# A change to a kernel

A Trainium2 kernel in raw Bass. Each change is traced through the code before it is run; then its result is given, and at the end why.

## The inputs

From the reference program:

~~~python
D_MODEL = 1024
BATCH = 1
SEQ = 512
DEPTH = 1
DEC_BATCH = 8
DEC_SEQ = 8
PAST_LEN = 4096
PAGE_SIZE = 128
D_MIX = D_MODEL
D_ATTN = D_MIX // 2
D_SSM = D_MIX - D_ATTN
HEAD_DIM = 64
N_HEADS = D_ATTN // HEAD_DIM
N_KV_HEADS = N_HEADS
ATTN_SCALE = HEAD_DIM ** -0.5
Q_BLOCK = 128
FORGET_BIAS_INIT = 3.0
SSM_GROUP = 16
N_SSM_GROUPS = D_SSM // SSM_GROUP
SSM_STATE = 64
DT_MIN = 1e-3
DT_MAX = 1e-1
N_EXPERTS = 64
TOP_K = 8
D_EXPERT = 256
D_SHARED = 256
ROUTE_SCALE = 2.5
ROUTER_BIAS_SCALE = 0.01
MOE_BLOCK = 128
RMS_EPS = 1e-6
IN_SPLITS = (D_ATTN, 2 * D_ATTN, 3 * D_ATTN, 3 * D_ATTN + N_HEADS)
D_IN = 3 * D_ATTN + N_HEADS + D_SSM
kernel_name = 'hymba_fox_s5_moe_step'
~~~

The reference program's inputs, by name, type and shape:

~~~text
x_prompt: float32 [1, 512, 1024]
x_sample: float32 [8, 8, 1024]
cache_k: float32 [1, 320, 128, 8, 64]
cache_v: float32 [1, 320, 128, 8, 64]
cache_logf: float32 [1, 320, 128, 8]
page_table: int32 [8, 32]
state_ssm_re: float32 [1, 8, 32, 64]
state_ssm_im: float32 [1, 8, 32, 64]
norm_mix_w: float32 [1, 1024]
w_in: float32 [1, 1024, 2056]
b_forget: float32 [1, 8]
q_norm_w: float32 [1, 64]
k_norm_w: float32 [1, 64]
lambda_re: float32 [1, 32, 64]
lambda_im: float32 [1, 32, 64]
log_dt: float32 [1, 32]
b_re: float32 [1, 32, 64, 16]
b_im: float32 [1, 32, 64, 16]
c_re: float32 [1, 32, 16, 64]
c_im: float32 [1, 32, 16, 64]
d_skip: float32 [1, 512]
w_glu: float32 [1, 512, 512]
b_glu: float32 [1, 512]
attn_out_norm_w: float32 [1, 512]
ssm_out_norm_w: float32 [1, 512]
w_out: float32 [1, 1024, 1024]
norm_ffn_w: float32 [1, 1024]
w_router: float32 [1, 1024, 64]
router_bias: float32 [1, 64]
w_gate_e: float32 [1, 64, 1024, 256]
w_up_e: float32 [1, 64, 1024, 256]
w_down_e: float32 [1, 64, 256, 1024]
w_gate_s: float32 [1, 1024, 256]
w_up_s: float32 [1, 1024, 256]
w_down_s: float32 [1, 256, 1024]
~~~

## The kernel

This version passes the check below. Parts that the changes do not touch are left out, as marked.

~~~python
import concourse.bass as bass
from concourse import mybir
from contextlib import ExitStack
import numpy as np
F32 = mybir.dt.float32
I32 = mybir.dt.int32
BF16 = mybir.dt.bfloat16
ALU = mybir.AluOpType
ACT = mybir.ActivationFunctionType
AX = mybir.AxisListType
P = 128
D = 1024
# ... lines 13 to 15 left out
T = SEQ + T_S
PT = SEQ // P
TT = PT + 1
KD = D // P
# ... lines 20 to 32 left out
NE = 64
TOPK = 8
# ... lines 35 to 53 left out
    sb = nc.alloc_sbuf_tensor
    m.ident = sb("ident", [P, P], F32)
    m.ones = sb("ones", [P, P], F32)
# ... lines 57 to 78 left out
def project(nc, a, o, m):
    sb, sem = nc.alloc_sbuf_tensor, m.sem
    m.columns = sb("columns", [P, 32], F32)
    m.kT = sb("kT", [P, HP, T], F32)
    m.qT = sb("qT", [P, HP, T], F32)
# ... lines 84 to 113 left out
    with (
        nc.sbuf_tensor("x_in", [P, TT, D], F32) as x_in,
        nc.sbuf_tensor("vec_rows", [32, P], F32) as vec_rows,
        nc.sbuf_tensor("w_in", [P, KD, D_IN], F32) as w_in,
# ... lines 118 to 123 left out
        nc.sbuf_tensor("fl", [P, 3, TT * NH], F32) as fl,
        nc.sbuf_tensor("page_col", [P, 2, 1], I32) as page_col,
        nc.sbuf_tensor("seq_after", [P, P], F32) as seq_after,
        nc.sbuf_tensor("after", [P, 2, NH], F32) as after,
        nc.sbuf_tensor("bias_part", [P, N_PART, 2, NH, PAGE], BF16) as bias_part,
        nc.psum_tensor("tr", [P, 2, 512], F32) as tr,
        nc.psum_tensor("pq", [P, 2, 512], F32) as pq,
        nc.psum_tensor("pv", [P, 512], F32) as pv,
        nc.psum_tensor("pf", [P, 512], F32) as pf,
        nc.psum_tensor("pu", [P, 2, 512], F32) as pu,
# ... lines 134 to 149 left out
        spare = m.mixT[:, :, :].rearrange("p a n -> p (a n)")
# ... lines 151 to 510 left out
GPS = NPG // GRP
N_GRP = DEC_B * GPS
ROWS = P
LAG = 2
RING = 3
ENG = mybir.EngineType
GB = 4
N_GB = NG // GB
def mixers(nc, a, o, m):
    sem = m.sem
# ... lines 521 to 544 left out
    m.w_gu = ring[:, :].rearrange("p (s g k n) -> p s g k n", g=2, k=KD, n=DE)
# ... lines 546 to 548 left out
    with ExitStack() as scope:
        sb = lambda *args: scope.enter_context(nc.sbuf_tensor(*args))
        ps = lambda *args: scope.enter_context(nc.psum_tensor(*args))
        flat = lambda x: x[:, :, :].rearrange("p a n -> p (a n)")
# ... lines 553 to 648 left out
        with nc.Block(no_gpsimd_drain=True) as block:
# ... lines 650 to 1224 left out
            def _(pe):
# ... lines 1226 to 1314 left out
                def e_block(b):
# ... lines 1316 to 1325 left out
                    for t in range(L - 1):
                        at = GC * (L - 1 - t)
# ... lines 1328 to 1443 left out
                            glu(c)
# ... lines 1445 to 1465 stand in the diff
    m.sums = nc.dram_tensor("sums_dram", (T * N_SUM, D), F32, kind="Internal").ap()
    psb = nc.alloc_sbuf_tensor
    m.xres = psb("xres", [P, TT, D], F32)
    m.pos = psb("pos", [P, TT, NE], F32)
    m.pick = psb("pick", [P, TT, NE, N_COL], mybir.dt.bfloat16)
# ... lines 1471 to 1486 stand in the diff
        m.w_dn_s = m.v[:, :, :].rearrange("p t n -> p (t n)")[:, 0:2 * D].rearrange("p (j n) -> p j n", j=2)
        w_router = sb("w_router", [P, KD, NE], F32)
        ffn_row = m.w_dn[:, 2, 0, :]
# ... lines 1490 to 1500 stand in the diff
        tok_i = sb("tok_r", [P, 3, TT], I32)
# ... lines 1502 to 1508 stand in the diff
        blk_no = sb("blk_no", [P, TAB // P], F32)
        n_hits = TAB // P * 2 * NE
# ... lines 1511 to 1517 stand in the diff
        hT = m.mixT
# ... lines 1519 to 1525 left out
        r_mm, score_done, mask_done, rank_mm, cum_done, exp_mm = (
# ... lines 1527 to 1532 stand in the diff
                for t in range(TT):
# ... lines 1534 to 1539 left out
                sp.dma_start(m.sums.rearrange("(r p) n -> p r n", p=P), zeros.unsqueeze(1).to_broadcast((P, N_SUM * T // P, D))).then_inc(cleared, 16)
# ... lines 1541 to 1544 left out
                sp.wait_ge(tr_mm, 2 * TT)
# ... lines 1546 to 1561 stand in the diff
                pool.memset(score[:, :, :], 1.0)
                pool.memset(zeros, 0.0)
                pool.iota(tok_i[:, 0, :], [[-P, TT]], base=T, channel_multiplier=-1)
                pool.iota(blk_no[:, :], [[P, TAB // P]], base=0, channel_multiplier=1, allow_small_or_imprecise_dtypes=True)
# ... lines 1566 to 1577 stand in the diff
                    act.activation(sq[k // 4][:, k % 4, :], m.mixT[:, k, :], ACT.Square).then_inc(sq_done, 1)
# ... lines 1579 to 1594 left out
                act.activation(score[0:T_S, PT, :], ps[0:T_S, 7, PT * NE:TT * NE], ACT.Sigmoid).then_inc(score_done, 1)
                for f in range(2):
                    act.wait_ge(gu_mm, f + 1)
                    b = 4 * f
                    act.activation(actT[:, f, 0:SEQ], ps[:, b, :], ACT.Silu)
                    act.activation(actT[:, f, SEQ:T], ps[:, b + 1, 0:T_S], ACT.Silu).then_inc(silu_done, 1)
            @block.vector
            def _(dve):
# ... lines 1603 to 1619 left out
                for t in range(TT):
                    n = rows(t)
                    for half in range(2):
                        x1 = m.xres[0:n, t, half * 512:(half + 1) * 512]
                        dve.wait_ge(o_mm, 2 * t + half + 1)
                        for i in range(2):
                            dve.drain()
                            at = slice(half * T_S, (half + 1) * T_S) if t == PT else slice(0, P)
# ... lines 1628 to 1639 left out
                    for half in range(2):
# ... lines 1641 to 1643 left out
                        tt(hT[:, 4 * half:4 * half + 4, cols(t)], ps[:, half, :].rearrange("p (k n) -> p k n", n=P)[:, :, 0:n], w, ALU.mult).then_inc(hT_done, 1)
# ... lines 1645 to 1653 left out
                dve.tensor_scalar(tok_f[:, 3, :], tok_f[:, 2, :], float(N_SUM), None, ALU.mult)
# ... lines 1655 to 1660 stand in the diff
                for t in range(TT):
# ... lines 1662 to 1666 left out
                tt(mask[:, :, :], rest[:, :, :], biased[:, :, :], ALU.is_lt).then_inc(mask_done, 1)
                dve.drain()
# ... lines 1669 to 1679 stand in the diff
                dve.drain()
# ... lines 1681 to 1683 left out
                run(r2, in2)
# ... lines 1685 to 1701 stand in the diff
                dve.tensor_copy(n_i[:, 2:3], r3[:, NE - 1:NE])
                dve.drain()
                ts(n_i[:, 3:4], n_i[:, 2:3], 2 * P - TRIPLE, None, ALU.bitwise_and)
                dve.drain()
# ... lines 1706 to 1783 stand in the diff
                dve.tensor_copy(tmp2, cnt_i[:, 1, :])
# ... lines 1785 to 1803 left out
                tt(actT[:, 0, SEQ:T], actT[:, 0, SEQ:T], ps[:, 1, 64:64 + T_S], ALU.mult).then_inc(act_done, 1)
# ... lines 1805 to 1808 left out
            def _(pe):
# ... lines 1810 to 1830 left out
                def ranks():
                    pe.wait_ge(mask_done, 1)
                    for t in range(TT + 1):
                        tiles = range(min(t + 1, TT))
                        for s in tiles:
# ... lines 1836 to 1841 stand in the diff
                        bank, at = ((7, c), (3, c - TAB // P), (6, c - 2 * TAB // P))[c // (TAB // P)]
                        last = pe.matmul(ps[0:1, bank, at * P:(at + 1) * P], entry[:, c:c + 1], m.ident[:, :], start=True, stop=True)
                    last.then_inc(exp_mm, 1)
                def shared(f, i, ks, part):
                    for k in ks:
                        w = w_gu_s[:, k, i * DE + f * P:i * DE + (f + 1) * P]
                        if part == 0:
                            last = pe.matmul(ps[:, 4 * f + 2 * i, :], w, hT[:, k, 0:SEQ], start=(k == 0), stop=(k == KD - 1))
                        else:
                            last = pe.matmul(ps[:, 4 * f + 1, i * 64:i * 64 + T_S], w, hT[:, k, SEQ:T], start=(k == 0), stop=(k == KD - 1))
                    return last
# ... lines 1853 to 1887 left out
                ranks()
# ... lines 1889 to 1897 stand in the diff
                shared(1, 1, range(KD), 1).then_inc(gu_mm, 1)
def experts(nc, a, o, m):
    sem = m.sem
    BF = mybir.dt.bfloat16
# ... lines 1902 to 1908 stand in the diff
        sums = [w_gu[:, t // 2, t % 2].rearrange("p k n -> p (k n)") for t in range(TT)]
# ... lines 1910 to 1920 left out
        ps_y = scope.enter_context(nc.psum_tensor("ps_y", [P, 2, 512], F32))
# ... lines 1922 to 1928 stand in the diff
        tr_mm, xT_act, xT_dve = sem("tr_mm_e"), sem("xT_act"), sem("xT_dve")
        gu_mm, silu_done, a_done, aT_mm, aT_done = (sem(x) for x in ("gu_mm", "silu_e", "a_done", "aT_mm", "aT_done"))
        dn_mm, y_act, y_dve, gate_done = (sem(x) for x in ("dn_mm_e", "y_act", "y_dve", "gate_e"))
# ... lines 1932 to 1934 left out
        def loops(eng):
            return registers(nc, eng, m.loop_tab, 3, 1, 2, MAX_LOOPS)[0]
# ... lines 1937 to 1960 stand in the diff
# ... lines 1961 to 1970 left out
            def _(pool):
                n_loops = loops(ENG.Pool)
                last_token, last_row = pool.to_reg(T - 1), pool.to_reg(T * N_SUM - 1)
                def gather(b, n_idx):
                    pool.wait_ge(idx_done, n_idx)
                    pool.sem_inc(pool_turns, 1)
# ... lines 1977 to 1983 left out
                def step_of(i, u):
                    gather(u, i * 2 + (u + 3))
                    pool.wait_ge(y_act, i * 2 + (u + 2))
                    pool.wait_ge(y_dve, i * 2 + (u + 2))
                    if u or not isinstance(i, int):
                        pool.wait_ge(scattered[1 - u], i * 16 + 16 * u)
                    pool.sem_inc(pool_turns, 1)
                    scatter(u)
# ... lines 1992 to 1997 left out
            def _(act):
                act.sem_inc(y_act, 1)
                n_loops = loops(ENG.Activation)
                def choices(n):
                    experts_of = registers(nc, ENG.Activation, m.exp_tab, n * QUAD, QUAD, 0, NE - 1)
# ... lines 2003 to 2007 left out
                def xT(b, tr):
                    act.wait_ge(tr_mm, tr)
# ... lines 2010 to 2019 stand in the diff
                    act.activation(ys[:, u, 0:512], ps_y[:, 0, :], ACT.Copy, scale=gate[:, u:u + 1]).then_inc(y_act, 1)
# ... lines 2021 to 2029 left out
            def _(dve):
                dve.sem_inc(y_dve, 1)
                n_loops = loops(ENG.DVE)
                def select(n):
                    experts_of = registers(nc, ENG.DVE, m.exp_tab, n * QUAD, QUAD, 0, NE - 1)
                    if not isinstance(n, int) or n:
                        dve.wait_ge(idx_mm, n)
                    for j in range(QUAD):
                        at = slice(j * BLK, (j + 1) * BLK)
# ... lines 2039 to 2041 left out
                def indices(b, n):
# ... lines 2043 to 2049 stand in the diff
                def destinations(u, step, turn):
                    dve.wait_ge(y_act, step + 1)
# ... lines 2052 to 2054 left out
                    dve.tensor_reduce(gate[:, u:u + 1], info[:, u, 4:N_COL], AX.X, ALU.add).then_inc(gate_done, 1)
# ... lines 2056 to 2072 left out
                def step_of(i, u, sums_at=None):
                    step = i * 2 + u
                    destinations(u, step, None if isinstance(i, int) else i * 16)
                    select(step + 2)
                    if sums_at is not None and sums_at > BEFORE + 2:
                        shared_sum(sums_at - 1)
                    dve.wait_ge(silu_done, step + 1)
                    dve.tensor_tensor(act_in[:, :], sil[:, :], ps_gu[:, DE:2 * DE], ALU.mult).then_inc(a_done, 1)
                    dve.wait_ge(aT_mm, step + 1)
                    dve.tensor_copy(aT[:, :, :].rearrange("p j n -> p (j n)"), ps_aT[:, 0:2 * P]).then_inc(aT_done, 1)
                    indices(u, step + 3)
# ... lines 2084 to 2090 stand in the diff
                    if sums_at is not None:
                        shared_sum(sums_at + 1)
# ... lines 2093 to 2100 left out
                for t in range(TT):
# ... lines 2102 to 2105 left out
                        dve.drain()
# ... lines 2107 to 2114 stand in the diff
                    if not isinstance(n, int) or n:
                        pe.wait_ge(idx_done, n)
                    for t in range(TT):
                        for j in range(QUAD):
                            at = slice(j * BLK, (j + 1) * BLK)
# ... lines 2120 to 2130 left out
                def shared(c):
                    t, half = PIECES[c]
                    if c:
                        pe.wait_ge(shared_added, c)
                    for j in range(2):
                        if t < PT:
                            last = pe.matmul(ps_sh[:, :], m.uT[:, j, cols(t)], m.w_dn_s[:, j, half * 512:(half + 1) * 512], start=(j == 0), stop=(j == 1))
                        else:
                            for half in range(2):
                                last = pe.matmul(ps_sh[half * T_S:(half + 1) * T_S, :], m.uT[:, j, cols(t)], m.w_dn_s[:, j, half * 512:(half + 1) * 512],
                                                 start=(j == 0), stop=(j == 1), skip_group_check=True, tile_position=(0, half * T_S))
                    last.then_inc(shared_mm, 1)
# ... lines 2143 to 2147 left out
                def step_of(step, turn, u, needed, lanes, shared_at=None):
# ... lines 2149 to 2155 stand in the diff
                        for at, place, tile in blocks:
                            last = pe.matmul(ps_gu[at, :].rearrange("p (g n) -> p g n", g=2), xgT[:, u, k, at],
                                             w_gu[:, place, :, k, :].rearrange("p s g n -> p (s g) n"),
                                             start=(k == 0), stop=(k == KD - 1), tile_position=tile)
                    last.then_inc(gu_mm, 1)
                    find(step + 2)
                    transposes(1 - u, turn, step + 1, (0,))
                    pe.wait_ge(a_done, step + 1)
                    for j in range(2):
                        last = pe.transpose(ps_aT[:, j * P:(j + 1) * P], act_in[:, j:DE:2], m.ident[:, :])
                    last.then_inc(aT_mm, 1)
                    transposes(1 - u, turn, step + 1, (1,))
# ... lines 2168 to 2173 stand in the diff
                            for at, place, tile in blocks:
                                last = pe.matmul(ps_y[at, n, :], aT[:, j, at],
                                                 w_dn[:, place, j, n * 512:(n + 1) * 512].rearrange("p s n -> p (s n)"),
                                                 start=(j == 0), stop=(j == 1), tile_position=tile)
                        last.then_inc(dn_mm, 1)
                    if shared_at is not None:
                        shared(shared_at + 1)
                def place(s):
                    return slice(s, s + 1)
                TWO = (((0, 2, place(0)), (2, 2, place(1))), ((0, 2, place(2)), (2, 2, place(3))))
# ... lines 2184 to 2206 stand in the diff
    def sem(name):
        m.sems.append(nc.alloc_semaphore(name))
        return m.sems[-1]
    m.sem = sem
# ... lines 2211 to 2234 left out
~~~

## The check

Each version is built for the chip and then run in the instruction-level simulator with its race detector on. The run must end, and the outputs must be finite and agree with the reference within bounds. A version can fail by a data race, a semaphore race, a deadlock, NaN or inf, wrong values, a read of memory that it has not written, or a refusal by the build. The simulator fills memory that was never written with NaN and refuses most reads of bytes that still belong to an earlier tile.

## Change 1, to the kernel above

~~~diff
--- before.py
+++ after.py
@@ -1445,21 +1445,24 @@
 BLK = 32
 QUAD = P // BLK
 PAIRED, TRIPLE = 4, 8
-MIN_TWO = 2 * PAIRED
-MAX_BLK = QUAD * (T * TOPK // P + NE) + 2 * MIN_TWO + 3 * TRIPLE + QUAD
+MIN_TWO, MIN_FOUR = 2 * PAIRED, 4
+MAX_BLK = QUAD * (T * TOPK // P + NE + 1) + 2 * MIN_TWO + 3 * TRIPLE
 TAB = 4 * P
 MAX_LOOPS = -(-MAX_BLK // (2 * QUAD))
+N_STEP = 2 * MAX_LOOPS + 4
 N_COL = 7
 assert (2 * MAX_LOOPS + 2) * QUAD <= TAB
 RING_W = 4
 N_SUM = 2
 def registers(nc, engine, table, at, n, low, high):
     return nc.values_load_multi_w_load_instructions(table[0:1, bass.ds(at, n)], engines=(engine,), min_val=low, max_val=high)[1]
-def load_gate_up(sp, a, m, e, s):
+def load_gate_up(sp, a, m, e, s, q):
     for i, name in enumerate(("w_gate_e", "w_up_e")):
-        sp.dma_start(m.w_gu[:, s, i, :, :], a[name][0, bass.ds(e, 1)].rearrange("e (p k) n -> p (e k) n", k=KD)).then_inc(m.w_in[s], 16)
-def load_down(sp, a, m, e, s):
-    sp.dma_start(m.w_dn[:, s, :, :], a["w_down_e"][0, bass.ds(e, 1)].rearrange("e (p j) n -> p (e j) n", j=2)).then_inc(m.w_in[s], 16)
+        sp.dma_start(m.w_gu[:, bass.ds(s, 1), i, :, :].rearrange("p s k n -> p (s k) n"),
+                     a[name][0, bass.ds(e, 1)].rearrange("e (p k) n -> p (e k) n", k=KD)).then_inc(m.gu_in[q % RING_W], 16)
+def load_down(sp, a, m, e, s, q):
+    sp.dma_start(m.w_dn[:, bass.ds(s, 1), :, :].rearrange("p s j n -> p (s j) n"),
+                 a["w_down_e"][0, bass.ds(e, 1)].rearrange("e (p j) n -> p (e j) n", j=2)).then_inc(m.dn_in[q % RING_W], 16)
 def mix_and_route(nc, a, o, m):
     sem = m.sem
     m.h_dram = nc.dram_tensor("h_dram", (T, D), F32, kind="Internal").ap()
@@ -1471,16 +1474,20 @@
     m.exp_tab = psb("exp_tab", [1, TAB], I32)
     m.use_tab = psb("use_tab", [1, TAB // QUAD, 2], I32)
     m.load_tab = psb("load_tab", [1, NE], I32)
+    m.slot_tab = psb("slot_tab", [1, NE], I32)
     m.free_tab = psb("free_tab", [1, NE], I32)
     m.loop_tab = psb("loop_tab", [1, 4], I32)
     m.w_dn = psb("w_dn", [P, RING_W, 2, D], F32)
     m.slots = psb("slots", [P, P], F32)
+    m.first_slots = psb("first_slots", [P, P], F32)
+    m.step_at = psb("step_at", [P, N_STEP], F32)
     m.none = psb("none", [P, 2], F32)
     m.sidx = psb("sidx", [P, 2, 1], I32)
     flat = lambda x: x[:, :, :].rearrange("p a n -> p (a n)")
     m.xg = flat(m.kT)[:, 0:2 * D].rearrange("p (b n) -> p b n", b=2)
     m.ys = flat(m.qT)[:, 0:2 * D].rearrange("p (b n) -> p b n", b=2)
-    m.w_in = [nc.alloc_semaphore(f"w_in_e{s}") for s in range(RING_W)]
+    m.gu_in = [nc.alloc_semaphore(f"gu_in_e{s}") for s in range(RING_W)]
+    m.dn_in = [nc.alloc_semaphore(f"dn_in_e{s}") for s in range(RING_W)]
     with ExitStack() as scope:
         sb = lambda *args: scope.enter_context(nc.sbuf_tensor(*args))
         w_out, w_gu_s = m.w_out, m.w_gu_s
@@ -1490,11 +1497,14 @@
         h_row, xn = m.w_dn[:, 0], m.w_dn[:, 1]
         st = sb("st_f", [P, 3, TT], F32)
         score = sb("score", [P, TT, NE], F32)
-        biased = sb("biased", [P, TT, NE], F32)
+        spare = flat(m.qT)
+        biased, rest = (spare[:, i * TT * NE:(i + 1) * TT * NE].rearrange("p (t e) -> p t e", e=NE) for i in range(2))
+        by_step = spare[:, 2 * TT * NE:2 * TT * NE + 7 * (N_STEP + QUAD)].rearrange("p (i n) -> p i n", i=7)
+        n_spare = 2 * TT * NE + 7 * (N_STEP + QUAD)
+        pool_rows = spare[:, n_spare:n_spare + 10 * NE].rearrange("p (i e) -> p i e", e=NE)
         top = sb("top", [P, TT, 8], F32)
         mask = sb("mask", [P, TT, NE], F32)
         gate = sb("gate", [P, TT, NE], F32)
-        rest = sb("rest", [P, TT, NE], F32)
         gsum = sb("gsum", [P, 2, TT], F32)
         part = m.v[:, :, :].rearrange("p t n -> p (t n)")[:, 2 * D:2 * D + TT * NE].rearrange("p (t e) -> p t e", e=NE)
         zeros = m.w_dn[:, 2, 1, :]
@@ -1502,7 +1512,11 @@
         tok_f = sb("tok_rf", [P, 4, TT], F32)
         cnt = m.t_two[:, :, :, :].rearrange("p j g x -> p (j g x)").rearrange("p (i e) -> p i e", e=NE)
         cnt_i = sb("cnt_i", [P, 2, NE], I32)
-        n_f = sb("n_f", [P, 12], F32)
+        n_f = sb("n_f", [P, 16], F32)
+        pool_f = sb("pool_f", [P, 6], F32)
+        step_i = sb("step_i", [P, 3, N_STEP + QUAD], I32)
+        pool_i = step_i[:, :, :].rearrange("p i n -> p (i n)")[:, 0:4 * NE].rearrange("p (i e) -> p i e", e=NE)
+        lane_f, lane_i = sb("lane_f", [P, 2, QUAD], F32), sb("lane_i", [P, QUAD], I32)
         n_i = sb("n_i", [P, 4], I32)
         loop_f = sb("loop_f", [1, 8], F32)
         exp_row = sb("exp_row", [P, NE], F32)
@@ -1511,7 +1525,7 @@
         hits = m.ssm_rows[:, 0:n_hits].rearrange("p (i a e) -> p i a e", i=TAB // P, a=2)
         found = m.ssm_rows[:, n_hits:n_hits + (2 * TAB // P + 2) * NE].rearrange("p (i e) -> p i e", e=NE)
         entry = sb("entry", [P, 2 * TAB // P + 2], F32)
-        free_i = sb("free_i", [1, NE], I32)
+        load_i = sb("load_i", [1, NE], I32)
         order_i = sb("order_i", [1, TAB // QUAD], I32)
         ps = scope.enter_context(nc.psum_tensor("ps_e8", [P, 8, 512], F32))
         sq = (m.kT, m.qT)
@@ -1527,6 +1541,15 @@
             sem(x) for x in ("r_mm", "score_done", "mask_done", "rank_mm", "cum_done", "exp_mm"))
         gu_mm, silu_done, act_done = (sem(x) for x in ("gus_mm", "silu_s", "act_s"))
         iota_done, tables_done, x_again, cleared = sem("iota_done"), sem("tables_done"), sem("x_again"), sem("cleared")
+        const_done, classes_done, keys_done, begun_mm, ranks_done, bits_done, steps_done, slots_done = (
+            sem(x) for x in ("const_r", "classes_done", "keys_done", "begun_mm", "ranks_done", "bits_done", "steps_done", "slots_done"))
+        (count, n_big, in2, r2, of2, in3, r3, of3, of4, r4, blocks, cum, pair, at4, hit, key) = (cnt[:, i, :] for i in range(16))
+        tmp, ord4, end4, end3, end2 = (biased[:, i, :] for i in range(5))
+        end, lanes4, order, first, tmp2, ord3 = in2, in3, count, n_big, cum, key
+        N2, S2, N3, S3, S4, A, S24, O3, B3, begun = (n_f[:, i:i + 1] for i in range(10))
+        n_of, half_less, odd, is_odd, step_a, step_b, step_c = (by_step[:, i, :] for i in range(7))
+        lane_of = lane_f[:, 1, :]
+        slot_row, load_row, free_row = (pool_rows[:, i, :] for i in range(3))
         with nc.Block(no_gpsimd_drain=True) as block:
             @block.sync
             def _(sp):
@@ -1546,16 +1569,14 @@
                 sp.wait_ge(h_out[0], 16 * 3)
                 sp.wait_ge(h_out[1], 16 * 2)
                 sp.wait_ge(tables_done, 1)
-                first = registers(nc, mybir.EngineType.SP, m.load_tab, 0, RING_W, 0, NE - 1)
-                for s in range(RING_W - 1):
-                    load_gate_up(sp, a, m, first[s], s)
-                    if s == 2:
-                        sp.wait_ge(cleared, 16)
-                    load_down(sp, a, m, first[s], s)
-                s = RING_W - 1
-                sp.wait_ge(gu_mm, 2)
-                load_gate_up(sp, a, m, first[s], s)
-                load_down(sp, a, m, first[s], s)
+                experts_of = registers(nc, ENG.SP, m.load_tab, 0, 2, 0, NE - 1)
+                slots_of = registers(nc, ENG.SP, m.slot_tab, 0, 2, 0, RING_W - 1)
+                sp.wait_ge(cleared, 16)
+                for q in range(2):
+                    if q:
+                        sp.wait_ge(gu_mm, 2)
+                    load_gate_up(sp, a, m, experts_of[q], slots_of[q], q)
+                    load_down(sp, a, m, experts_of[q], slots_of[q], q)
                 sp.wait_ge(ws_dn_in, 16)
             @block.gpsimd
             def _(pool):
@@ -1566,12 +1587,88 @@
                 pool.iota(exp_row[:, :], [[1, NE]], base=0, channel_multiplier=0, allow_small_or_imprecise_dtypes=True)
                 pool.drain()
                 pool.sem_inc(iota_done, 1)
-                pool.iota(m.slots[:, :], [[1, P]], base=0, channel_multiplier=0, allow_small_or_imprecise_dtypes=True)
+                for tile in (m.slots, m.first_slots):
+                    pool.iota(tile[:, :], [[1, P]], base=0, channel_multiplier=0, allow_small_or_imprecise_dtypes=True)
                 pool.memset(m.none[:, 0:1], float(T))
                 pool.memset(m.none[:, 1:2], float(T * N_SUM))
+                pool.iota(step_i[:, 0, 0:N_STEP], [[1, N_STEP]], base=0, channel_multiplier=0)
+                pool.iota(step_i[:, 0, N_STEP:], [[P, QUAD]], base=0, channel_multiplier=1)
                 pool.wait_ge(ms_mm, 1)
                 pool.memset(m.xg, 0.0)
                 pool.drain()
+                pool.sem_inc(const_done, 1)
+                tt, ts = pool.tensor_tensor, pool.tensor_scalar
+                A2, A4, S24_A, A_S2, minus_S4, S4_A = (pool_f[:, i:i + 1] for i in range(6))
+                of_pair, keep, rank, twos, fours, free = (pool_rows[:, i, :] for i in range(3, 9))
+                pool.wait_ge(classes_done, 1)
+                tt(twos, of2, r2, ALU.mult)
+                tt(fours, of4, r4, ALU.mult)
+                tt(rank, of3, r3, ALU.mult)
+                ts(pool_i[:, 1, :], r3, 3.0, -5.0, ALU.mult, ALU.add)
+                pool.drain()
+                tt(twos, twos, rank, ALU.add)
+                ts(fours, fours, -1.0, None, ALU.add)
+                pool.drain()
+                tt(pool_i[:, 0, :], twos, fours, ALU.add)
+                pool.drain()
+                pool.sem_inc(ranks_done, 1)
+                ts(A2, A, 2.0, None, ALU.mult)
+                tt(A4, A, S4, ALU.add)
+                tt(S24_A, S24, A, ALU.subtract)
+                tt(A_S2, A, S2, ALU.subtract)
+                ts(minus_S4, S4, -1.0, None, ALU.mult)
+                tt(S4_A, S4, A, ALU.subtract)
+                pool.drain()
+                ts(step_c, odd, S2, A_S2, ALU.mult, ALU.add)
+                ts(step_a, n_of, S24, minus_S4, ALU.is_lt, ALU.mult)
+                ts(step_b, n_of, A4, S24_A, ALU.is_lt, ALU.mult)
+                ts(is_odd, n_of, A2, None, ALU.is_lt)
+                pool.drain()
+                tt(step_c, step_c, half_less, ALU.add)
+                tt(step_a, step_a, step_b, ALU.add)
+                pool.drain()
+                tt(step_c, step_c, is_odd, ALU.mult)
+                tt(step_a, step_a, n_of, ALU.add)
+                pool.drain()
+                tt(step_a, step_a, step_c, ALU.add)
+                pool.drain()
+                ts(lane_of, step_a[:, N_STEP:], float(QUAD), None, ALU.mult)
+                ts(m.step_at[:, :], step_a[:, 0:N_STEP], float(P), None, ALU.mult)
+                pool.drain()
+                tt(lane_of, lane_of, lane_f[:, 0, :], ALU.add)
+                pool.drain()
+                pool.sem_inc(steps_done, 1)
+                ts(keep, pair, A, None, ALU.is_ge)
+                tt(of_pair, of2, pair, ALU.mult)
+                ts(fours, at4, -1.0, None, ALU.add)
+                ts(rank, pair, A, S4_A, ALU.is_gt, ALU.mult)
+                ts(slot_row, of4, 2.0, None, ALU.mult)
+                pool.drain()
+                tt(keep, keep, of2, ALU.mult)
+                tt(fours, fours, of4, ALU.mult)
+                tt(rank, rank, of2, ALU.mult)
+                pool.wait_ge(bits_done, 1)
+                tt(slot_row, slot_row, pool_i[:, 2, :], ALU.add)
+                ts(free, pool_i[:, 1, :], 0.0, S24, ALU.max, ALU.add)
+                pool.drain()
+                tt(keep, keep, of3, ALU.add)
+                tt(of_pair, of_pair, fours, ALU.add)
+                tt(free, free, of3, ALU.mult)
+                tt(rank, rank, of4, ALU.add)
+                pool.drain()
+                tt(keep, keep, pool_i[:, 3, :], ALU.mult)
+                ts(fours, of_pair, A, None, ALU.min)
+                tt(rank, rank, of_pair, ALU.add)
+                pool.drain()
+                tt(slot_row, slot_row, keep, ALU.add)
+                tt(free, free, fours, ALU.add)
+                pool.drain()
+                ts(load_row, slot_row, float(NE), None, ALU.mult)
+                tt(free_row, free, rank, ALU.add)
+                pool.drain()
+                tt(load_row, load_row, exp_row[:, :], ALU.add)
+                pool.drain()
+                pool.sem_inc(slots_done, 1)
             @block.scalar
             def _(act):
                 for k in range(8):
@@ -1655,6 +1752,21 @@
                 dve.drain()
                 for c in range(3):
                     dve.tensor_copy(m.pick[:, :, :, c], over_experts(tok_f[:, c, :]))
+                dve.wait_ge(const_done, 1)
+                dve.tensor_scalar(lane_i[:, :], step_i[:, 0, N_STEP:], QUAD - 1, None, ALU.bitwise_and)
+                dve.tensor_scalar(step_i[:, 1, N_STEP:], step_i[:, 0, N_STEP:], QUAD.bit_length() - 1, None, ALU.arith_shift_right)
+                dve.drain()
+                dve.tensor_copy(lane_f[:, 0, :], lane_i[:, :])
+                dve.tensor_copy(step_i[:, 0, N_STEP:], step_i[:, 1, N_STEP:])
+                dve.drain()
+                dve.tensor_scalar(step_i[:, 1, :], step_i[:, 0, :], 1, None, ALU.arith_shift_right)
+                dve.tensor_scalar(step_i[:, 2, :], step_i[:, 0, :], 1, None, ALU.bitwise_and)
+                dve.tensor_copy(n_of, step_i[:, 0, :])
+                dve.drain()
+                dve.tensor_copy(half_less, step_i[:, 1, :])
+                dve.tensor_copy(odd, step_i[:, 2, :])
+                dve.drain()
+                tt(half_less, half_less, n_of, ALU.subtract)
                 dve.wait_ge(score_done, 1)
                 tt(biased[:, :, :], score[:, :, :], m.router_bias.unsqueeze(1).to_broadcast((P, TT, NE)), ALU.add)
                 dve.drain()
@@ -1669,11 +1781,10 @@
                 tt(gate[:, :, :], score[:, :, :], mask[:, :, :], ALU.mult)
                 dve.drain()
                 dve.tensor_reduce(gsum[:, 0, :], gate[:, :, :], AX.X, ALU.add)
-                (count, n_big, in2, r2, of2, in3, r3, of3, of4, r4, b4, end, order, first, tmp, tmp2) = (cnt[:, i, :] for i in range(16))
                 stt = dve.scalar_tensor_tensor
                 ts = dve.tensor_scalar
-                N2, N3, W2, W3, B3, B4, O3, O4 = (n_f[:, i:i + 1] for i in range(8))
                 run = lambda out, x: dve.tensor_tensor_scan(out, m.ones[:, 0:NE], x, 0.0, ALU.mult, ALU.add)
+                at_p = blk_no[:, 0:1]
                 dve.wait_ge(rank_mm, 1)
                 dve.tensor_copy(count, ps[:, 3, TT * NE:(TT + 1) * NE])
                 ts(cnt_i[:, 0, :], ps[:, 3, TT * NE:(TT + 1) * NE], float(P - 1), None, ALU.add)
@@ -1685,17 +1796,18 @@
                 ts(n_big, cnt_i[:, 1, :], 1.0, None, ALU.max)
                 dve.drain()
                 dve.tensor_copy(n_i[:, 0:1], r2[:, NE - 1:NE])
+                ts(cnt_i[:, 0, :], r2, -1.0, None, ALU.add)
                 dve.drain()
                 ts(n_i[:, 1:2], n_i[:, 0:1], 2 * P - PAIRED, None, ALU.bitwise_and)
+                ts(cnt_i[:, 1, :], cnt_i[:, 0, :], 1, None, ALU.arith_shift_right)
                 dve.drain()
                 dve.tensor_copy(N2, n_i[:, 1:2])
+                dve.tensor_copy(pair, cnt_i[:, 1, :])
                 dve.drain()
                 stt(of2, r2, N2, in2, ALU.is_le, ALU.mult)
-                ts(W2, N2, float(MIN_TWO), None, ALU.max)
+                ts(S2, N2, float(MIN_TWO), 0.5, ALU.max, ALU.mult)
                 dve.drain()
                 stt(in3, count, float(3 * BLK), of2, ALU.is_le, ALU.subtract)
-                ts(B3, W2, 2.0, None, ALU.mult)
-                ts(O3, N2, -1.0, None, ALU.add)
                 dve.drain()
                 run(r3, in3)
                 dve.drain()
@@ -1706,78 +1818,107 @@
                 dve.tensor_copy(N3, n_i[:, 3:4])
                 dve.drain()
                 stt(of3, r3, N3, in3, ALU.is_le, ALU.mult)
-                ts(W3, N3, float(TRIPLE), None, ALU.max)
-                tt(O4, O3, N3, ALU.add)
+                ts(S3, N3, float(TRIPLE), 3.0 / QUAD, ALU.max, ALU.mult)
+                ts(O3, N3, -1.0, float(NE), ALU.mult, ALU.add)
                 dve.drain()
                 tt(tmp, of2, of3, ALU.add)
-                stt(B4, W3, 3.0, B3, ALU.mult, ALU.add)
                 dve.drain()
                 ts(of4, tmp, -1.0, 1.0, ALU.mult, ALU.add)
                 dve.drain()
                 run(r4, of4)
-                stt(b4, n_big, float(QUAD), of4, ALU.mult, ALU.mult)
-                dve.drain()
-                run(end, b4)
-                stt(order, r2, -1.0, of2, ALU.add, ALU.mult)
-                stt(tmp, r3, O3, of3, ALU.add, ALU.mult)
-                stt(tmp2, r4, O4, of4, ALU.add, ALU.mult)
-                dve.drain()
-                stt(end, end, B4, of4, ALU.add, ALU.mult)
-                tt(order, order, tmp, ALU.add)
-                ts(r3, r3, 3.0, B3, ALU.mult, ALU.add)
-                stt(r2, r2, 2.0, of2, ALU.mult, ALU.mult)
-                dve.drain()
-                tt(order, order, tmp2, ALU.add)
-                tt(r3, r3, of3, ALU.mult)
-                tt(end, end, r2, ALU.add)
-                stt(b4, of2, 2.0, b4, ALU.mult, ALU.add)
-                dve.drain()
-                tt(end, end, r3, ALU.add)
-                stt(b4, of3, 3.0, b4, ALU.mult, ALU.add)
-                dve.drain()
-                tt(first, end, b4, ALU.subtract)
-                dve.tensor_reduce(n_f[:, 8:9], end, AX.X, ALU.max)
+                tt(blocks, n_big, of4, ALU.mult)
+                dve.drain()
+                run(cum, blocks)
+                dve.drain()
+                ts(n_i[:, 0:1], cum[:, NE - 1:NE], float(MIN_FOUR), 1.0, ALU.max, ALU.add)
+                tt(at4, cum, blocks, ALU.subtract)
+                dve.drain()
+                ts(n_i[:, 1:2], n_i[:, 0:1], 1, None, ALU.arith_shift_right)
+                stt(hit, tmp, float(2 * TAB), at4, ALU.mult, ALU.add)
+                dve.drain()
+                ts(S4, n_i[:, 1:2], 2.0, None, ALU.mult)
+                ts(hit, hit, at_p, None, ALU.is_le)
+                dve.drain()
+                ts(A, S2, S4, -2.0, ALU.min, ALU.add)
+                tt(S24, S2, S4, ALU.add)
+                dve.tensor_reduce(begun, hit, AX.X, ALU.add)
+                dve.drain()
+                dve.sem_inc(classes_done, 1)
+                ts(key, pair, A, float(P - 1), ALU.is_ge, ALU.mult)
+                ts(ord4, at4, A, 2.0, ALU.min, ALU.mult)
+                ts(B3, S24, float(QUAD), None, ALU.mult)
+                ts(end4, cum, S2, float(QUAD), ALU.add, ALU.mult)
+                stt(end2, r2, 2.0, of2, ALU.mult, ALU.mult)
+                dve.drain()
+                tt(key, key, pair, ALU.max)
+                stt(ord4, ord4, N2, r4, ALU.min, ALU.add)
+                ts(end3, r3, 3.0, B3, ALU.mult, ALU.add)
+                tt(end4, end4, of4, ALU.mult)
+                stt(ord3, r3, O3, of3, ALU.add, ALU.mult)
+                dve.drain()
+                ts(hit, key, at_p, begun, ALU.is_equal, ALU.mult).then_inc(keys_done, 1)
+                tt(ord4, ord4, of4, ALU.mult)
+                tt(end3, end3, of3, ALU.mult)
+                tt(end, end2, end4, ALU.add)
+                ts(lanes4, blocks, float(QUAD), None, ALU.mult)
+                dve.drain()
+                tt(ord3, ord3, ord4, ALU.add)
+                tt(end, end, end3, ALU.add)
+                stt(lanes4, of2, 2.0, lanes4, ALU.mult, ALU.add)
+                dve.drain()
+                stt(lanes4, of3, 3.0, lanes4, ALU.mult, ALU.add)
+                dve.wait_ge(ranks_done, 1)
+                ts(pool_i[:, 2, :], pool_i[:, 0, :], 1, None, ALU.bitwise_and)
+                ts(pool_i[:, 3, :], pool_i[:, 0, :], 2, None, ALU.bitwise_and)
+                ts(pool_i[:, 1, :], pool_i[:, 1, :], 2, None, ALU.arith_shift_right).then_inc(bits_done, 1)
+                dve.wait_ge(begun_mm, 1)
+                tt(order, r2, ps[:, 3, TAB - NE:TAB], ALU.add)
+                dve.drain()
+                tt(first, end, lanes4, ALU.subtract)
+                tt(order, order, of2, ALU.mult)
+                dve.wait_ge(steps_done, 1)
                 for i in range(TAB // P):
-                    ts(hits[:, i, 1, :], end, blk_no[:, i:i + 1], None, ALU.is_gt)
-                dve.drain()
+                    ts(hits[:, i, 1, :], end, lane_of[:, i:i + 1], None, ALU.is_gt)
+                dve.drain()
+                tt(order, order, ord3, ALU.add)
                 ts(tmp, first, float(BLK), 1.0, ALU.mult, ALU.add)
                 for i in range(TAB // P):
-                    stt(hits[:, i, 0, :], first, blk_no[:, i:i + 1], hits[:, i, 1, :], ALU.is_le, ALU.mult)
-                ts(tmp2, order, blk_no[:, 0:1], None, ALU.is_equal)
-                dve.drain()
+                    stt(hits[:, i, 0, :], first, lane_of[:, i:i + 1], hits[:, i, 1, :], ALU.is_le, ALU.mult)
+                dve.drain()
+                dve.wait_ge(slots_done, 1)
+                ts(tmp2, order, -1.0, at_p, ALU.add, ALU.is_equal)
+                stt(order, order, float(RING_W), slot_row, ALU.mult, ALU.add)
                 tt(m.pos[:, :, :], ps[:, 3, 0:TT * NE].rearrange("p (t e) -> p t e", t=TT), tmp.unsqueeze(1).to_broadcast((P, TT, NE)), ALU.add)
+                dve.drain()
                 for i, row in ((0, exp_row[:, :]), (TAB // P, order)):
                     tt(found[:, i:i + TAB // P, :], hits[:, :, 0, :], row.unsqueeze(1).to_broadcast((P, TAB // P, NE)), ALU.mult)
-                for i, row in ((2 * TAB // P, exp_row[:, :]), (2 * TAB // P + 1, end)):
+                for i, row in ((2 * TAB // P, load_row), (2 * TAB // P + 1, free_row)):
                     tt(found[:, i, :], tmp2, row, ALU.mult)
                 dve.drain()
                 dve.tensor_reduce(entry[:, :], found[:, :, :], AX.X, ALU.add).then_inc(cum_done, 1)
                 tt(m.pos[:, :, :], m.pos[:, :, :], mask[:, :, :], ALU.mult)
-                ts(loop_f[:, 0:1], n_f[0:1, 2:3], 1.0 / PAIRED, None, ALU.mult)
-                ts(loop_f[:, 1:2], n_f[0:1, 5:6], 1.0 / (2 * QUAD), None, ALU.mult)
-                tt(loop_f[:, 2:3], n_f[0:1, 8:9], n_f[0:1, 5:6], ALU.subtract)
+                tt(loop_f[:, 1:2], n_f[0:1, 5:6], n_f[0:1, 4:5], ALU.add)
+                tt(loop_f[:, 3:4], n_f[0:1, 6:7], n_f[0:1, 3:4], ALU.add)
+                dve.tensor_copy(m.loop_tab[:, 0:1], n_f[0:1, 5:6])
+                ts(m.loop_tab[:, 2:3], n_f[0:1, 6:7], 0.5, None, ALU.mult)
                 dve.drain()
                 ts(m.pos[:, :, :], m.pos[:, :, :], 1.0, None, ALU.subtract)
-                ts(loop_f[:, 3:4], loop_f[:, 2:3], 1.0, None, ALU.max)
-                dve.tensor_copy(m.loop_tab[:, 0:2], loop_f[:, 0:2])
-                dve.drain()
-                ts(loop_f[:, 4:5], loop_f[:, 3:4], float(2 * QUAD - 1), n_f[0:1, 5:6], ALU.add, ALU.add)
-                dve.drain()
-                dve.tensor_copy(m.loop_tab[:, 2:3], loop_f[:, 4:5])
-                dve.drain()
-                ts(m.loop_tab[:, 3:4], m.loop_tab[:, 2:3], QUAD.bit_length(), None, ALU.arith_shift_right)
+                ts(m.loop_tab[:, 1:2], loop_f[:, 1:2], 0.5, None, ALU.mult)
+                ts(m.loop_tab[:, 3:4], loop_f[:, 3:4], 0.5, None, ALU.mult)
                 dve.wait_ge(exp_mm, 1)
                 lanes = ps[0:1, 3, 0:TAB].rearrange("o (s j) -> o s j", j=QUAD)[:, :, QUAD - 1]
-                dve.tensor_copy(m.load_tab[:, :], ps[0:1, 6, 0:NE])
-                ts(free_i[:, :], ps[0:1, 6, P:P + NE], float(QUAD - 1), None, ALU.add)
-                dve.tensor_copy(order_i[:, :], lanes)
+                dve.tensor_copy(load_i[:, :], ps[0:1, 6, 0:NE])
+                ts(m.free_tab[:, :], ps[0:1, 6, P:P + NE], 1.0, None, ALU.max)
+                ts(order_i[:, :], lanes, float(RING_W), None, ALU.max)
                 dve.tensor_copy(m.exp_tab[:, :], ps[0:1, 7, 0:TAB])
                 dve.drain()
+                ts(m.load_tab[:, :], load_i[:, :], NE - 1, None, ALU.bitwise_and)
+                ts(m.slot_tab[:, :], load_i[:, :], NE.bit_length() - 1, None, ALU.arith_shift_right)
+                dve.drain()
                 dve.sem_inc(tables_done, 1)
-                ts(m.free_tab[:, :], free_i[:, :], QUAD.bit_length() - 1, None, ALU.arith_shift_right)
-                ts(m.use_tab[:, :, 0], order_i[:, :], 1.0, None, ALU.add)
+                ts(m.use_tab[:, :, 0], order_i[:, :], RING_W.bit_length() - 1, None, ALU.arith_shift_right)
                 ts(m.use_tab[:, :, 1], order_i[:, :], RING_W - 1, None, ALU.bitwise_and)
-                dve.tensor_copy(cnt_i[:, 0, :], order)
+                dve.tensor_copy(cnt_i[:, 0, :], pool_rows[:, 6, :])
                 dve.drain()
                 ts(cnt_i[:, 1, :], cnt_i[:, 0, :], N_SUM - 1, None, ALU.bitwise_and)
                 dve.drain()
@@ -1836,6 +1977,9 @@
                             last = pe.matmul(ps[:, 3, t * NE:(t + 1) * NE], (m.tri_strict if s == t else m.ones)[0:rows(s), :], mask[0:rows(s), s, :],
                                              start=(s == 0), stop=(s == tiles[-1]))
                     last.then_inc(rank_mm, 1)
+                def begun_by_pair():
+                    pe.wait_ge(keys_done, 1)
+                    pe.matmul(ps[:, 3, TAB - NE:TAB], m.ones[:, :], hit, start=True, stop=True).then_inc(begun_mm, 1)
                 def entries():
                     pe.wait_ge(cum_done, 1)
                     for c in range(2 * TAB // P + 2):
@@ -1889,9 +2033,10 @@
                 shared(0, 0, range(KD // 2, KD), 0)
                 shared(0, 0, range(KD), 1)
                 shared(0, 1, range(KD), 0)
+                begun_by_pair()
                 shared(0, 1, range(KD), 1).then_inc(gu_mm, 1)
+                shared(1, 0, range(KD), 0)
                 entries()
-                shared(1, 0, range(KD), 0)
                 shared(1, 0, range(KD), 1)
                 pe.wait_ge(tables_done, 1)
                 shared(1, 1, range(KD), 0)
@@ -1902,7 +2047,7 @@
     use_tab = m.use_tab[:, :, :].rearrange("o s c -> o (s c)")
     with ExitStack() as scope:
         sb = lambda *args: scope.enter_context(nc.sbuf_tensor(*args))
-        w_gu, w_dn, w_in = m.w_gu, m.w_dn, m.w_in
+        w_gu, w_dn, gu_in, dn_in = m.w_gu, m.w_dn, m.gu_in, m.dn_in
         flat = lambda x: x[:, :, :].rearrange("p a n -> p (a n)")
         xg, ys, slots, none, sidx = m.xg, m.ys, m.slots, m.none, m.sidx
         xgT = flat(m.mixT)[:, 0:2 * KD * P].rearrange("p (b k n) -> p b k n", b=2, k=KD)
@@ -1922,7 +2067,7 @@
         ps_sh = scope.enter_context(nc.psum_tensor("ps_sh", [P, 512], F32))
         PIECES = [(t, half) for t in range(PT) for half in range(2)] + [(PT, None)]
         BEFORE = 4
-        w_ready, pool_turns = sem("w_ready"), sem("pool_turns")
+        gu_ready, dn_ready, pool_turns = sem("gu_ready"), sem("dn_ready"), sem("pool_turns")
         sel_done, tg_done, idx_mm, idx_done = (sem(x) for x in ("sel_done", "tg_done", "idx_mm", "idx_done"))
         gathered = [sem("gathered0"), sem("gathered1")]
         scattered = [sem("scattered0"), sem("scattered1")]
@@ -1937,24 +2082,30 @@
         with nc.Block(no_gpsimd_drain=True) as block:
             @block.sync
             def _(sp):
-                for s in range(RING_W):
-                    sp.wait_ge(w_in[s], 48)
-                    sp.sem_inc(w_ready, 1)
-                expert = free = None
-                for e in range(RING_W, NE):
-                    s, r = e % RING_W, e // RING_W
-                    if s == 0:
-                        expert = registers(nc, ENG.SP, m.load_tab, e, RING_W, 0, NE - 1)
-                        free = registers(nc, ENG.SP, m.free_tab, e - RING_W, RING_W, 1, 2 * MAX_LOOPS)
-                    sp.wait_ge(gu_mm, free[s])
-                    load_gate_up(sp, a, m, expert[s], s)
-                    if e > RING_W:
-                        sp.wait_ge(w_in[s - 1], 48 * (r + 1) if s else 48 * r)
-                        sp.sem_inc(w_ready, 1)
-                    sp.wait_ge(dn_mm, free[s] * 2)
-                    load_down(sp, a, m, expert[s], s)
-                sp.wait_ge(w_in[RING_W - 1], 48 * (NE // RING_W))
-                sp.sem_inc(w_ready, 1)
+                def gate_up_landed(q):
+                    sp.wait_ge(gu_in[q % RING_W], 32 * (q // RING_W + 1))
+                    sp.sem_inc(gu_ready, 1)
+                def down_landed(q):
+                    sp.wait_ge(dn_in[q % RING_W], 16 * (q // RING_W + 1))
+                    sp.sem_inc(dn_ready, 1)
+                gate_up_landed(0)
+                down_landed(0)
+                expert = slot = free = None
+                for q in range(2, NE):
+                    if q == 2 or q % RING_W == 0:
+                        n = 2 if q == 2 else RING_W
+                        expert = registers(nc, ENG.SP, m.load_tab, q, n, 0, NE - 1)
+                        slot = registers(nc, ENG.SP, m.slot_tab, q, n, 0, RING_W - 1)
+                        free = registers(nc, ENG.SP, m.free_tab, q, n, 1, 2 * MAX_LOOPS + 1)
+                    i = q - 2 if q < RING_W else q % RING_W
+                    gate_up_landed(q - 1)
+                    sp.wait_ge(gu_mm, free[i])
+                    load_gate_up(sp, a, m, expert[i], slot[i], q)
+                    down_landed(q - 1)
+                    sp.wait_ge(dn_mm, free[i] * 2)
+                    load_down(sp, a, m, expert[i], slot[i], q)
+                gate_up_landed(NE - 1)
+                down_landed(NE - 1)
                 n_loops = loops(ENG.SP)
                 all_gathers, all_scatters = sp.to_reg(n_loops * 16 + 16), sp.to_reg(n_loops * 16)
                 for u in range(2):
@@ -2010,10 +2161,10 @@
                     act.copy(xgT[:, b, 0:4, :].rearrange("p k n -> p (k n)"), ps_xT[:, 0, :]).then_inc(xT_act, 1)
                 def step_of(i, u):
                     choices(i * 2 + (u + 2))
-                    act.wait_ge(gu_mm, i * 2 + (u + 1))
+                    act.wait_ge(gu_mm, i * 2 + (u + 2))
                     act.activation(sil[:, :], ps_gu[:, 0:DE], ACT.Silu).then_inc(silu_done, 1)
                     xT(1 - u, i * 4 + (2 * u + 3))
-                    act.wait_ge(dn_mm, i * 4 + (2 * u + 1))
+                    act.wait_ge(dn_mm, i * 4 + (2 * u + 3))
                     if not isinstance(i, int):
                         act.wait_ge(scattered[u], i * 16)
                     act.wait_ge(gate_done, i * 2 + (u + 1))
@@ -2043,7 +2194,8 @@
                     dve.wait_ge(idx_mm, n)
                     dve.tensor_copy(info[:, b, :], ps_idx[:, 0:N_COL])
                     dve.drain()
-                    dve.tensor_scalar(slots[:, :], slots[:, :], float(P), None, ALU.add)
+                    step = slice(n, n + 1) if isinstance(n, int) else bass.ds(n, 1)
+                    dve.tensor_tensor(slots[:, :], m.first_slots[:, :], m.step_at[:, step].to_broadcast((P, P)), ALU.add)
                     dve.scalar_tensor_tensor(code[:, b, :], info[:, b, 0:2], float(TOPK), info[:, b, 2:4], ALU.mult, ALU.add)
                     dve.drain()
                     dve.tensor_tensor(idx[:, b, :], none[:, 0:1], code[:, b, 0:1], ALU.subtract).then_inc(idx_done, 1)
@@ -2084,7 +2236,7 @@
                     xT(1 - u, i * 4 + (2 * u + 4))
                     if sums_at is not None:
                         shared_sum(sums_at)
-                    dve.wait_ge(dn_mm, i * 4 + (2 * u + 2))
+                    dve.wait_ge(dn_mm, i * 4 + (2 * u + 4))
                     if not isinstance(i, int):
                         dve.wait_ge(scattered[u], i * 16)
                     dve.tensor_scalar(ys[:, u, 512:D], ps_y[:, 1, :], gate[:, u:u + 1], None, ALU.mult).then_inc(y_dve, 1)
@@ -2107,8 +2259,10 @@
                     dve.sem_inc(sum_done, 1)
             @block.tensor
             def _(pe):
-                n_two, n_three = registers(nc, ENG.PE, m.loop_tab, 0, 2, 2, MAX_LOOPS)
+                n_mix, n_four, n_two = registers(nc, ENG.PE, m.loop_tab, 0, 3, 2, MAX_LOOPS)
                 n_loops = loops(ENG.PE)
+                pe.sem_inc(gu_mm, 1)
+                pe.sem_inc(dn_mm, 2)
                 def find(n):
                     pe.wait_ge(sel_done, n + 1)
                     pe.wait_ge(tg_done, n + 1)
@@ -2149,7 +2303,7 @@
                     blocks = [(slice(j * BLK, (j + n) * BLK), place, (0, j * BLK) if n < QUAD else None) for j, n, place in lanes]
                     if shared_at is not None and shared_at > BEFORE + 2:
                         shared(shared_at - 1)
-                    pe.wait_ge(w_ready, needed)
+                    pe.wait_ge(gu_ready, needed)
                     pe.wait_ge(xT_act, step + 1)
                     pe.wait_ge(xT_dve, step + 1)
                     for k in range(KD):
@@ -2168,6 +2322,7 @@
                     if shared_at is not None:
                         shared(shared_at)
                     pe.wait_ge(aT_done, step + 1)
+                    pe.wait_ge(dn_ready, needed)
                     for n in range(2):
                         pe.wait_ge((y_act, y_dve)[n], step + 1)
                         for j in range(2):
@@ -2184,23 +2339,27 @@
                 THREE = (((0, 1, place(0)), (1, 1, place(0)), (2, 1, place(0)), (3, 1, place(1))),
                          ((0, 2, place(1)), (2, 2, place(2))),
                          ((0, 1, place(2)), (1, 1, place(3)), (2, 1, place(3)), (3, 1, place(3))))
-                step_of(0, 16, 0, 2, TWO[0], BEFORE)
-                step_of(1, 32, 1, 4, TWO[1], BEFORE + 3)
-                with pe.Fori(1, n_two) as i:
+                def weights_of(step):
+                    return nc.s_assert_within(registers(nc, ENG.PE, use_tab, step * 2, 1, 1, NE)[0], 1, NE)
+                def whole_step(step, turn, u, shared_at=None):
+                    needed, at = registers(nc, ENG.PE, use_tab, step * 2, 2, 0, NE)
+                    needed = nc.s_assert_within(needed, 1, NE)
+                    at = nc.s_assert_within(at, 0, RING_W - 1)
+                    step_of(step, turn, u, needed, ((0, QUAD, bass.ds(at, 1)),), shared_at)
+                step_of(0, 16, 0, weights_of(0), TWO[0], BEFORE)
+                whole_step(1, 32, 1, BEFORE + 3)
+                with pe.Fori(1, n_mix) as i:
+                    step_of(i * 2, i * 16 + 16, 0, weights_of(i * 2), TWO[0])
+                    whole_step(i * 2 + 1, i * 16 + 32, 1)
+                with pe.Fori(n_mix, n_four) as i:
                     for u in range(2):
-                        step_of(i * 2 + u, i * 16 + 16 * (u + 1), u, i * PAIRED + 2 * (u + 1), TWO[u])
-                with pe.Fori(n_two, n_three, 3) as i:
+                        whole_step(i * 2 + u, i * 16 + 16 * (u + 1), u)
+                with pe.Fori(n_four, n_two) as i:
+                    for u in range(2):
+                        step_of(i * 2 + u, i * 16 + 16 * (u + 1), u, weights_of(i * 2 + u), TWO[u])
+                with pe.Fori(n_two, n_loops, 3) as i:
                     for v in range(6):
-                        step = i * 2 + v
-                        needed = registers(nc, ENG.PE, use_tab, step * 2, 1, 1, NE)[0]
-                        step_of(step, i * 16 + 16 * (v // 2 + v % 2 + 1), v % 2, needed, THREE[v % 3])
-                with pe.Fori(n_three, n_loops) as i:
-                    for u in range(2):
-                        step = i * 2 + u
-                        needed, at = registers(nc, ENG.PE, use_tab, step * 2, 2, 0, NE)
-                        needed = nc.s_assert_within(needed, 1, NE)
-                        at = nc.s_assert_within(at, 0, RING_W - 1)
-                        step_of(step, i * 16 + 16 * (u + 1), u, needed, ((0, QUAD, bass.ds(at, 1)),))
+                        step_of(i * 2 + v, i * 16 + 16 * (v // 2 + v % 2 + 1), v % 2, weights_of(i * 2 + v), THREE[v % 3])
 def build(nc, a, o):
     m = Memory()
     m.sems = []
~~~

### Trace

1. The hunks in order.
 - Constants: `MIN_FOUR`, `MAX_BLK`, `N_STEP`; loaders take `q`, a runtime slot `s`, and semaphores `gu_in`/`dn_in` in place of `w_in`.
 - Tables: `slot_tab`, `first_slots`, `step_at` are new. `biased` and `rest` move into `m.qT`, and `by_step` and `pool_rows` are new there.
 - `cnt` rows are renamed; `pool_f`, `step_i`, `lane_f`, `lane_i`, `load_i` are new, as are eight semaphores.
 - SP preloads two experts, not four.
 - Pool gains a long arithmetic stream; DVE's table code is rewritten.
 - PE gains `begun_by_pair` and moves `entries()`.
 - Experts: `gu_ready`/`dn_ready`, waits offset by one step, slots taken from `first_slots + step_at`, and new PE loops.

2. Sizes. SEQ = 512, T_S = 64 (DEC_BATCH × DEC_SEQ), T = 576, PT = 4, TT = 5. T·TOPK/P = 36. MAX_BLK = 4·(36+64+1) + 16 + 24 = 444; MAX_LOOPS = ceil(444/8) = 56; N_STEP = 116. The assert gives (112+2)·4 = 456 ≤ 512. `qT` holds HP·T floats; with 8 heads of 64, HP is plausibly 4, so 2304. The `spare` use is 640 + 7·120 = 1480, then 10·64 = 640, ending at 2120. It fits in 2304.

3. Is `qT` free when written? `sq = (m.kT, m.qT)` holds the squares, eight k of them, four in each, read by PE for a norm. Bank 6 of `ps` is written by matmuls over `sq`. DVE writes `by_step` after `const_done`, which Pool raises after `pool.wait_ge(ms_mm, 1)`; the passing code puts `memset(m.xg)`, in `kT`, behind that same wait. `ms_mm` marks the norm matmuls, so the `qT` reads are finished too. DVE's `biased` write follows the `const_done` wait. Closed.

4. `m.ys` is also in `qT`: columns 0 to 2047. It is written in experts, a later Block. `pool_rows` row 6 is read by DVE at `cnt_i[:, 0, :]` before that. Separate blocks close this.

5. Pool inputs. `classes_done` is a `sem_inc` after `dve.drain()`, so `of2, r2, of3, r3, of4, r4, A, S24, S2, S4, pair, at4` have landed. Does DVE overwrite any of these while Pool reads? After `classes_done`, DVE writes `key` (row 15), `ord4, end4, end3, end2` (`biased`), `hit` (row 14), `end`=`in2`, `lanes4`=`in3`, `ord3`=`key`, `order`=`count`, `first`=`n_big`, `tmp2`=`cum`. Pool reads none of in2, in3, count, n_big, cum, key. `B3` is column 8 of `n_f`, distinct from Pool's columns. `tmp` is `biased` row 0, and Pool reads no `biased` row. Closed.

6. `biased` has 5 rows of shape [P, NE], so `tmp, ord4, end4, end3, end2` use all five. `biased` is last read by the mask `is_lt`, with a drain before `tmp`. Closed.

7. `ord3` aliases `key`. The group writes `tt(key, key, pair, max)` and `stt(ord3, r3, O3, of3)` with no drain between, both to row 15. What happens to `hit`? After the group's drain, `ts(hit, key, at_p, begun, is_equal, mult)` reads row 15. If `ord3` came second, `hit` would compare `ord3`, not `key`. Listing order: `tt(key...)`, `stt(ord4...)`, `ts(end3...)`, `tt(end4...)`, `stt(ord3...)`, `dve.drain()`, `ts(hit, key, ...)`. The unpacking `(count, n_big, in2, r2, of2, in3, r3, of3, of4, r4, blocks, cum, pair, at4, hit, key)` counts 16, with `key` last. The second line is `end, lanes4, order, first, tmp2, ord3 = in2, in3, count, n_big, cum, key`: six to six, so `ord3 = key`. The alias is real.

8. Could the shared row be harmless? Row 15 for a partition p: `key` is `max(pair, 127 if pair ≥ A else 0)`. `ord3` is `(r3 + O3)·of3`, with O3 = 64 − N3. For an expert not of class three it is 0; for a class-three one, 64 − N3 + r3. So `hit` = (ord3 == p)·begun: every non-three expert contributes `begun` on partition 0, and pairs contribute nothing on p = 1, 2, and so on. `begun_by_pair` multiplies with `ones`, summing over partitions, giving for every non-three expert begun[0].

9. What is intended? `begun[p]` counts four-class experts whose `at4` ≤ p. For a pair expert the sum selects begun[pair], the four-class experts whose `at4` is at most its pair. Trip: N2 = 8, pairs 0 to 3. Pair 0 would get begun[0], pair 1 begun[1]. With the alias both get begun[0], the number with at4 ≤ 0, that is 1 when the first four-class expert has at least one block. Then `order` = r2 + 1 for all pairs, while `ord4` = min(2·min(at4, A), N2) + r4 for fours. Say S2 = 4, A = 2 and fours with at4 = 0, 1, 2: ord4 is 1, 4, 7. Pairs r2 = 1..4 give 2, 3, 4, 5. Order 4 occurs twice, 6 not at all. The intended begun for pair 1 is 2, giving 5 and 6 for r2 = 3, 4, with no clash. A permutation is broken.

10. Does the drain-free write-write ordering matter? DVE is strict FIFO per the Trainium skill, so the second write likely stands. Two writes of one row without a drain between may also be reported by a race detector; the printed code elsewhere avoids a dependent access without a drain. Here `tt(key, key, pair, max)` and `stt(ord3, ...)` are same-engine writes to the same bytes. The Trainium skill's same-engine warning concerns a read after a write, and it does not say whether a write after a write is reported.

11. Re-check of step 7 against later use: `tt(ord3, ord3, ord4, ALU.add)` comes one drain after `ts(hit, key, ...)`, reading row 15. That `ord3` is intact, so only `hit` suffers. Nothing rewrites `key` between the alias write and `hit`.

12. Consequence. `ts(tmp2, order, -1.0, at_p, add, is_equal)` finds, for each partition, the expert with order p + 1. A duplicated position sums two experts in `entry`: `load_row` is slot·64 + expert, so the sum packs a bogus slot and expert. The empty position gives 0, expert 0. `load_tab` is masked to 63; `slot_tab` is the shift by 6 and could reach 6, above `RING_W - 1`, for which `registers` states a bound of 3. Free steps also sum. `use_tab` is built from `order`, so PE takes weights from slots holding other experts. Outcomes: wrong weights, hence finite wrong values; a slot out of bounds; or a summed `free` making SP wait on a step that PE cannot reach, hence a hang.

13. Other places, briefly. PE bank 3 for `begun_by_pair`: columns 448..511; counts occupy 0..383, so disjoint, and `start=True` clears only bits. DVE reads columns 0..319 again after `begun_mm`, ordered. `entries` rewrites bank 3 after `cum_done`, which follows the `pos` read of the same bank. Semaphores: `gu_in[q % 4]` counts 32 per q, and the next q on a semaphore comes after the landed wait of q − 4. `gu_mm` primed by 1 makes `free` ≥ 1 pass. Pool to DVE: `pool_i` is written by DVE after `ranks_done`, and `step_i` was consumed into floats before `classes_done`. These close.

14. Ranking. The `key`/`ord3` alias lies in a straight DVE stream on every schedule. Against that, a race report of the write pair is possible on the same lines, since the two writes carry no drain; the values are certainly corrupted whenever fours begin beyond pair 0. A bad order table with summed free steps stops SP or PE readily, yet bad weights with proper termination are also possible. The undrained overlapping write on one engine is met earliest, if the detector counts it. The forecast leans to the table's consequences: duplicated load entries give wrong experts' weights, with a hang or bound failure next likely.

Verdict before the run: it gives wrong values (chance of passing: 7 in 100).

### Result

The version was refused by the build.

~~~text
AssertionError: tensor_tensor on nc.gpsimd: an integer add needs in0, in1 and out of one dtype, got dt.float32, dt.float32 and dt.int32 (neuron-cc: NCC_EBIR028 "Integer TensorTensor operation add requires matching dtypes for all operands"); convert first, or use nc.vector.tensor_tensor
  line 2391, in kernel: build(nc, a, o)
  line 2372, in build: stage(nc, a, o, m)
  line 1581, in mix_and_route: @block.gpsimd
  line 1612, in _: tt(pool_i[:, 0, :], twos, fours, ALU.add)
~~~

## Trying a fix

The message refuses `tt(pool_i[:, 0, :], twos, fours, ALU.add)`: on Pool an integer add must have one dtype, but `twos` and `fours` are float32 while `pool_i`, a view of the I32 tile `step_i`, is int32. The change's new Pool stream brings this line in. Two other lines after `bits_done` mix dtypes, with int32 as an input and a float32 output: `slot_row` adds `pool_i[:, 2, :]` and `keep` multiplies by `pool_i[:, 3, :]`. A repair must add in float32 and convert through `tensor_scalar`, whose float-to-int form at `pool_i[:, 1, :]` the build had already passed. `fours` can hold the sum, leaving `twos` for the parity read; `load_row` and `free_row` are idle until later. Step 7's separate fault also needs mending: `ord3` overwrites `key` before `hit`. `rest` is likely dead after the mask, so its first row serves.

~~~diff
--- before.py
+++ after.py
@@ -1546,5 +1546,5 @@
         (count, n_big, in2, r2, of2, in3, r3, of3, of4, r4, blocks, cum, pair, at4, hit, key) = (cnt[:, i, :] for i in range(16))
         tmp, ord4, end4, end3, end2 = (biased[:, i, :] for i in range(5))
-        end, lanes4, order, first, tmp2, ord3 = in2, in3, count, n_big, cum, key
+        end, lanes4, order, first, tmp2, ord3 = in2, in3, count, n_big, cum, rest[:, 0, :]
         N2, S2, N3, S3, S4, A, S24, O3, B3, begun = (n_f[:, i:i + 1] for i in range(10))
         n_of, half_less, odd, is_odd, step_a, step_b, step_c = (by_step[:, i, :] for i in range(7))
@@ -1610,5 +1610,7 @@
                 ts(fours, fours, -1.0, None, ALU.add)
                 pool.drain()
-                tt(pool_i[:, 0, :], twos, fours, ALU.add)
+                tt(fours, twos, fours, ALU.add)
+                pool.drain()
+                ts(pool_i[:, 0, :], fours, 1.0, None, ALU.mult)
                 pool.drain()
                 pool.sem_inc(ranks_done, 1)
@@ -1649,7 +1651,9 @@
                 tt(rank, rank, of2, ALU.mult)
                 pool.wait_ge(bits_done, 1)
-                tt(slot_row, slot_row, pool_i[:, 2, :], ALU.add)
+                ts(load_row, pool_i[:, 2, :], 1.0, None, ALU.mult)
+                ts(free_row, pool_i[:, 3, :], 1.0, None, ALU.mult)
                 ts(free, pool_i[:, 1, :], 0.0, S24, ALU.max, ALU.add)
                 pool.drain()
+                tt(slot_row, slot_row, load_row, ALU.add)
                 tt(keep, keep, of3, ALU.add)
                 tt(of_pair, of_pair, fours, ALU.add)
@@ -1657,5 +1661,5 @@
                 tt(rank, rank, of4, ALU.add)
                 pool.drain()
-                tt(keep, keep, pool_i[:, 3, :], ALU.mult)
+                tt(keep, keep, free_row, ALU.mult)
                 ts(fours, of_pair, A, None, ALU.min)
                 tt(rank, rank, of_pair, ALU.add)
~~~

Every Pool `tensor_tensor` in the new stream now has float32 operands only, with a drain between each conversion and its use, and small integers convert exactly. `hit` reads an intact `key`, so pairs and fours form one load order. No space is added. The risks are a left-out later read of `rest`, a further build rule on Pool's `tensor_scalar` forms, and a race in the rewritten experts loops that the refusal hid. A pass is more likely than not. Chance of passing: 66 in 100.

The patched version passed the check.

The run confirms that the Pool stream with converted operands builds and that the whole kernel then passes; it was not run on a chip. The patch cures the fault and gives up no part of the change, at the price of one more drain and three more `tensor_scalar` conversions. Its form was a choice, though the try says that a repair must take it: the message offers converting first or `nc.vector.tensor_tensor`. No run tested the conversions after `bits_done` or the move of `ord3` alone, and taking `rest` as dead was a guess at left-out lines.

## Why change 1 failed

The rule comes from the message: on Pool, an integer `tensor_tensor` add needs `in0`, `in1` and `out` of one dtype, so a sum of float rows cannot be converted by the add's own output. Before the change the class arithmetic ran on DVE, and the printed Pool lines held no two-tensor arithmetic, so the rule had nothing to refuse. The build stopped at its first offender; whether it refuses the two later mixed lines is not run.

On a chip. The build refuses this version, so no program exists and nothing reaches a chip.

The trace in hindsight. Step 5 is where Pool's new stream was traced. It checked who writes and overwrites Pool's inputs and never set the dtypes of the operands side by side; step 13 closed `pool_i` on ordering alone. The declarations were in view: `step_i` is `I32`, and `pool_rows` lies on the float `qT`. The Trainium skill's GPSIMD page ties Pool's exact integer add to inputs and output of one 32-bit integer dtype, a hint that the mixed form is a separate case.

Steps 7 to 9 found a second fault in the code: `ord3` shares `key`'s row and overwrites it before `hit` reads it. The patched version separates the two, but no run shows what the alias alone does, and a build refusal comes before any value.

Step 8's count, that non-three experts all contribute `begun` on partition 0, holds. Step 9's example miscounts: with N2 = 8 the aliased pairs r2 = 1 to 8 take orders 2 to 9, so 6 is taken, 4 and 7 occur twice, and, with no fours beyond the three it names, 10 and 11 are missing; the broken permutation stands. Step 9 also leaves out that `key` sends pairs at or above `A` to partition 127, so only pairs below `A` were meant to select begun[pair]. Step 14 ranked only run-time faults and left out the build.

To carry over. When elementwise work moves to Pool, write the declared dtype of each operand, through its views, beside every `tensor_tensor`; an integer add there needs both inputs and the output of one dtype, so float32 inputs with an int32 output are refused, and the message offers converting first or `nc.vector.tensor_tensor`.
